# A change to a kernel

A Trainium2 kernel in Tile for eight cores. Each change is traced through the code before it is run; then its result is given, and at the end why.

## The inputs

From the reference program:

~~~python
D_MODEL = 1024
BATCH = 1
SEQ = 2048
DEPTH = 1
N_MIXERS = 4
EPS = 1e-6
D_FF = 4 * D_MODEL
A_CHUNK = 128
A_GROUPS = 8
A_WIDTH = D_MODEL
A_GDIM = A_WIDTH // A_GROUPS
B_WIDTH = D_MODEL
B_KSIZE = 3
C_WINDOWS = (2, 4, 8, 16)
C_GROUPS = len(C_WINDOWS)
C_GDIM = D_MODEL // C_GROUPS
D_HEADS = 16
D_LAT = 128
D_VDIM = D_MODEL // D_HEADS
D_IDX_HEADS = 8
D_IDX_DIM = 64
D_TOPK_MAX = 256
D_QBLOCK = 128
D_SPLITS = (D_HEADS * D_LAT,
            D_HEADS * D_LAT + D_LAT,
            D_HEADS * D_LAT + D_LAT + D_IDX_HEADS * D_IDX_DIM,
            D_HEADS * D_LAT + D_LAT + D_IDX_HEADS * D_IDX_DIM + D_IDX_DIM)
D_IN_COLS = D_SPLITS[-1] + D_IDX_HEADS
kernel_name = "hybrid_interleaved_sgu_conv_pool_dsa"
_drawn_inputs = setup_float32
def setup_float32(seed: int = 0) -> dict:
    key = jax.random.key(0)
    ks = iter(jax.random.split(key, 32))
    nA, nB, nC, nD = _type_counts()
    f32 = jnp.float32
    def nrm(shape, scale):
        return jax.random.normal(next(ks), shape, f32) * scale
    def gain(shape):
        return 1.0 + 0.02 * jax.random.normal(next(ks), shape, f32)
    return {
        "x": jax.random.normal(next(ks), (BATCH, SEQ, D_MODEL), f32),
        "norm_mix_g": gain((DEPTH, D_MODEL)),
        "norm_mlp_g": gain((DEPTH, D_MODEL)),
        "final_g": gain((D_MODEL,)),
        "a_w_in": nrm((nA, D_MODEL, 2 * A_WIDTH), D_MODEL ** -0.5),
        "a_v_g": gain((nA, A_WIDTH)),
        "a_w_s": nrm((nA, A_GROUPS, A_CHUNK, A_CHUNK), A_CHUNK ** -0.5),
        "a_b_s": gain((nA, A_GROUPS, A_CHUNK)),
        "a_w_out": nrm((nA, A_WIDTH, D_MODEL), A_WIDTH ** -0.5),
        "b_w_in": nrm((nB, D_MODEL, 3 * B_WIDTH), D_MODEL ** -0.5),
        "b_conv_w": nrm((nB, B_KSIZE, 1, B_WIDTH), B_KSIZE ** -0.5),
        "b_w_out": nrm((nB, B_WIDTH, D_MODEL), B_WIDTH ** -0.5),
        "c_w_in": nrm((nC, D_MODEL, D_MODEL), D_MODEL ** -0.5),
        "c_w_grp": nrm((nC, C_GROUPS, C_GDIM, C_GDIM), C_GDIM ** -0.5),
        "c_scale": gain((nC, D_MODEL)),
        "d_w_in": nrm((nD, D_MODEL, D_IN_COLS), D_MODEL ** -0.5),
        "d_kv_g": gain((nD, D_LAT)),
        "d_w_uv": nrm((nD, D_HEADS, D_LAT, D_VDIM), D_LAT ** -0.5),
        "d_w_out": nrm((nD, D_HEADS * D_VDIM, D_MODEL), (D_HEADS * D_VDIM) ** -0.5),
        "mlp_w1": nrm((DEPTH, D_MODEL, D_FF), D_MODEL ** -0.5),
        "mlp_w2": nrm((DEPTH, D_FF, D_MODEL), D_FF ** -0.5),
    }
def setup_float32(seed=0):
    import zlib
    import numpy as np
    out = dict(_drawn_inputs(seed))
    spreads = {}
    factors = {'norm_mix_g': 3.306,
     'norm_mlp_g': 12.53,
     'final_g': 9.009,
     'a_v_g': 26.976,
     'a_b_s': 18.958}
    for name, (base, spread) in spreads.items():
        noise = np.random.default_rng([zlib.crc32(name.encode()), seed]).standard_normal(out[name].shape)
        drawn = base * np.exp(spread * noise) if base else spread * noise
        out[name] = __import__('jax').numpy.asarray(drawn.astype(out[name].dtype))
    for name, factor in factors.items():
        out[name] = (out[name] * factor).astype(out[name].dtype)
    return out
def setup_inputs():
    return {k: jnp.asarray(v).astype(jnp.bfloat16) for k, v in setup_float32(0).items()}
~~~

## The kernel

This version passes the check below.

~~~python
from concourse import mybir, bass
from concourse.libnrt import PhysicalAddress, get_dma_mask_from_physical, logical_to_physical_core_id
from concourse.masks import make_identity
BF = mybir.dt.bfloat16
F32 = mybir.dt.float32
F32R = mybir.dt.float32r
ACT = mybir.ActivationFunctionType
ALU = mybir.AluOpType
EPS = 1e-6
ENG = mybir.EngineType
N_ARMS = 128
PIECES = [(0, 64, 2), (64, 32, 4), (96, 32, 4)]
def input_shard_spec():
    return {"x": (None, ("core_a", "core_b", "hbm"), None)}
def kernel(tc, ins, outs):
    nc = tc.nc
    x = ins["x"][0]
    w_in = ins["a_w_in"][0]
    w_s = ins["a_w_s"][0]
    w_out = ins["a_w_out"][0]
    w1 = ins["mlp_w1"][0]
    w2 = ins["mlp_w2"][0]
    out = outs[0][0]
    pid = nc.sync.partition_id()
    with (
        tc.sbuf_pool(name="w", bufs=22) as wp,
        tc.sbuf_pool(name="c", bufs=1) as cp,
        tc.sbuf_pool(name="a", bufs=1) as ap,
        tc.psum_pool(name="ps", bufs=1) as pp,
    ):
        def mm_ps():
            return pp.tile([128, 512], F32, name="mm", tag="bank", bufs=8)
        def tr_ps(n=4):
            return pp.tile([128, n, 128], BF, name="tr", tag="bank", bufs=8)
        small = cp.tile([8, 128], BF, name="small")
        small2 = cp.tile([128, 128], BF, name="small2")
        nc.gpsimd.dma_start(out=small[:], in_=ins["norm_mix_g"][0].rearrange("(k p) -> k p", p=128))
        w_in_r = w_in.rearrange("(k p) c -> p k c", p=128)
        vblk, ublk, oblk, w1blk, w2blk = [], [], [], [], []
        for b in range(4):
            vblk.append(wp.tile([128, 2, 1024], BF, name="wblk"))
        def load_v(e, k, c=slice(0, 1024)):
            e.dma_start(out=vblk[k // 2][:, k % 2, c], in_=w_in_r[:, k, 1024 + c.start:1024 + c.stop])
        H = [slice(0, 512), slice(512, 1024)]
        xTr = [ap.tile([128, 8, 128], BF, name=f"xTr{t}") for t in range(2)]
        fgp = {}
        ws = cp.tile([128, 8, 128], BF, name="ws", tag="ws")
        wsT = cp.tile([128, 8, 128], BF, name="wsT")
        bB = cp.tile([128, 8, 128], BF, name="bB")
        with tc.manual_schedule(engines={ENG.SP}):
            def load_xT(t, k0, k1):
                nc.sync.dma_start_transpose(out=xTr[t][:, k0:k1, :], in_=x[128 * t:128 * t + 128, 128 * k0:128 * k1])
            load_xT(0, 0, 4)
            load_v(nc.scalar, 0, slice(0, 512))
            load_v(nc.scalar, 0, slice(512, 1024))
            load_xT(1, 0, 4)
            for k in range(1, 3):
                load_v(nc.scalar, k)
            load_xT(0, 4, 8)
            for k in range(3, 5):
                load_v(nc.scalar, k)
            load_xT(1, 4, 6)
            load_v(nc.sync, 5)
            load_xT(1, 6, 8)
            for k in range(6, 8):
                load_v(nc.sync, k)
            nc.scalar.preload_act_table(ACT.Gelu_apprx_tanh)
            for i in range(4):
                t_ = wp.tile([128, 8, 256], BF, name="wblk")
                nc.sync.dma_start(out=t_[:], in_=w_in_r[:, :, i * 256:(i + 1) * 256])
                ublk.append(t_)
                if i == 2:
                    nc.sync.dma_start(out=bB[:], in_=ins["a_b_s"][0].partition_broadcast(128))
                if i == 1:
                    nc.sync.dma_start_transpose(out=ws[:].rearrange("s g t -> s (g t)").unsqueeze(1), in_=w_s.rearrange("g t s -> (g t) s"))
            w_out_r = w_out.rearrange("(k p) c -> p k c", p=128)
            for b in range(4):
                t_ = wp.tile([128, 2, 1024], BF, name="wblk")
                for i in range(2 if b == 3 else 1):
                    n = 1 if b == 3 else 2
                    nc.sync.dma_start(out=t_[:, i:i + n, :], in_=w_out_r[:, 2 * b + i:2 * b + i + n, :])
                oblk.append(t_)
            w1_r = w1.rearrange("(k p) c -> p k c", p=128)
            for b in range(16):
                t_ = wp.tile([128, 8, 256], BF, name="wblk")
                nc.sync.dma_start(out=t_[:], in_=w1_r[:, :, b * 256:(b + 1) * 256])
                w1blk.append(t_)
        fg = cp.tile([128, 1024], BF, name="fg")
        fgp[2] = cp.tile([128, 512], BF, name="fgp2", tag="ws")
        fgp[4] = cp.tile([128, 256], BF, name="fgp4")
        warm = cp.tile([128, 512], BF, name="warm")
        nc.vector.memset(warm[:], 0.0)
        nc.vector.memset(small2[:], 0.0)
        ident = cp.tile([128, 128], BF, name="ident")
        make_identity(nc, ident[:])
        triu = cp.tile([128, 128], BF, name="triu")
        nc.gpsimd.memset(triu[:], 1.0)
        nc.gpsimd.affine_select(out=triu[:], in_=triu[:], compare_op=ALU.is_ge, fill=0.0, base=0,
                                pattern=[[1, 128]], channel_multiplier=-1)
        with tc.manual_schedule(engines={ENG.Pool}):
            for j, g in ((8, "a_v_g"), (0, "norm_mlp_g")):
                nc.gpsimd.dma_start(out=small2[j:j + 8, :], in_=ins[g][0].rearrange("(k p) -> k p", p=128))
        mhalf = cp.tile([128, 2], F32, name="mhalf")
        nc.vector.memset(mhalf[:], -0.5)
        epst = cp.tile([128, 1], F32, name="epst")
        nc.vector.memset(epst[:], EPS)
        pair, pairb = {}, {}
        for h_ in (2, 4):
            n = 128 // h_
            m = cp.tile([128, 128], BF, name=f"pairb{h_}")
            nc.gpsimd.tensor_copy(m[:, 0:n], ident[:, 0:n])
            for h in range(1, h_):
                nc.gpsimd.tensor_tensor(m[:, 0:n], m[:, 0:n], ident[:, n * h:n * h + n], ALU.add)
            for h in range(1, h_):
                nc.gpsimd.tensor_copy(m[:, n * h:n * h + n], m[:, 0:n])
            pairb[h_] = m
            pair[h_] = cp.tile([128, 128], F32, name=f"pair{h_}")
            nc.gpsimd.tensor_copy(pair[h_][:], m[:])
        junk = cp.tile([128, 1024], BF, name="junk")
        junkv = cp.tile([128, 512], BF, name="junkv")
        def rstd_of(ms, name, ms2=None):
            r = ap.tile([128, 1], F32, name=name)
            bias = epst
            if ms2 is not None:
                bias = ap.tile([128, 1], F32, name=name + "e")
                nc.vector.tensor_scalar(bias[:], ms, EPS, None, ALU.add)
                ms = ms2
            nc.scalar.activation(r[:], ms, ACT.Sqrt, bias=bias[:])
            nc.vector.reciprocal(r[:], r[:])
            return r
        xTa = ap.tile([128, 8, 2, 128], BF, name="xTa")
        xT = [xTa[:, :, t, :] for t in range(2)]
        junk4 = ap.tile([128, 4, 512], BF, name="junk4", tag="x1T")
        un = ap.tile([128, 2, 2, 256], F32, name="un", tag="x1T")
        usT = [ap.tile([128, 8, 128], BF, name=f"usT{t}") for t in range(2)]
        uT = ap.tile([128, 8, 2, 128], BF, name="uT", tag="uT")
        sT = [ap.tile([128, 8, 128], BF, name=f"sT{t}", tag=f"p{t}") for t in range(2)]
        ones = cp.tile([128, 128], BF, name="ones")
        nc.vector.memset(ones[:], 1.0)
        ones32 = cp.tile([128, 128], F32, name="ones32")
        nc.vector.memset(ones32[:], 1.0)
        x1T = ap.tile([128, 8, 2, 128], BF, name="x1T", tag="x1T")
        smT = cp.tile([128, 3, 8], F32, name="smT")
        v = [ap.tile([128, 1024], BF, name=f"v{t}", tag=f"p{t}") for t in range(2)]
        vh = [ap.tile([128, 1024], BF, name=f"vh{t}", tag=f"q{t}") for t in range(2)]
        x1 = ap.tile([128, 1024], BF, name="x1r")
        x1p = [ap.tile([128, 1024 // H_], BF, name=f"x1p{p}") for p, (_, _, H_) in enumerate(PIECES)]
        x1Tb = [ap.tile([128, 8, 128], BF, name=f"x1Tb{t}", tag=f"q{t}") for t in range(2)]
        x1P = ap.tile([128, 8, 128], BF, name="x1P", tag="p1")
        PJ = [(0, 4), (4, 2), (6, 2)]
        rr2 = [None, None]
        order = tc.manual_schedule(engines={ENG.PE, ENG.DVE, ENG.Activation, ENG.Pool})
        with order:
            wps = mm_ps()
            def warm_pe(n, cols=512):
                for _ in range(n):
                    nc.tensor.matmul(wps[:, 0:cols], warm[:, 0:128], warm[:, 0:cols], start=True, stop=True)
            warm_pe(5)
            def small_T():
                ps = mm_ps()
                nc.tensor.matmul(ps[:, 0:16], small2[:], ident[:, 0:16], start=True, stop=True)
                nc.vector.tensor_copy(smT[:, 1:3, :].rearrange("p j k -> p (j k)"), ps[:, 0:16])
            def transposes(src):
                out_ = []
                for i in range(2):
                    ps = tr_ps()
                    for k in range(4):
                        nc.tensor.transpose(ps[:, k, :], src[:, (4 * i + k) * 128:(4 * i + k + 1) * 128], ident[:])
                    out_.append(ps)
                return out_
            sq1 = ap.tile([128, 8, 2, 128], BF, name="sq1", tag="uT")
            sqa = ap.tile([128, 2, 2, 128], BF, name="sqa")
            sqb = ap.tile([128, 2, 2, 128], BF, name="sqb")
            def sq_add(o, a, b):
                nc.vector.tensor_tensor(o, a, b, ALU.add)
            def xg1(t, k, g=None):
                g = smT[:, 0, :] if g is None else g
                nc.vector.tensor_scalar(xTa[:, k, t, :], xTr[t][:, k, :], g[:, k:k + 1], None, ALU.mult)
            def sq_x(t, k0, k1):
                nc.scalar.activation(sq1[:, k0:k1, t, :], xTr[t][:, k0:k1, :], ACT.Square, scale=1.0 / 32.0)
            def ws_T():
                nc.vector.tensor_tensor(wsT[:], ws[:], triu[:].unsqueeze(1).to_broadcast([128, 8, 128]), ALU.mult)
            vps = [[mm_ps() for _ in range(2)] for _ in range(2)]
            def do_v(t, k, cs=(0, 1)):
                for c in cs:
                    nc.tensor.matmul(vps[t][c][:], xTa[:, k, t, :], vblk[k // 2][:, k % 2, H[c]], start=k == 0, stop=k == 7)
            gps = mm_ps()
            nc.tensor.matmul(gps[:, 0:8], small[:], ident[0:8, 0:8], start=True, stop=True)
            warm_pe(1, 256)
            for k in range(4):
                xg1(0, k, gps)
            nc.vector.tensor_copy(smT[:, 0, :], gps[:, 0:8])
            for t in range(2):
                sq_x(t, 0, 4)
            for k in range(4):
                xg1(1, k)
            for k in range(2):
                do_v(0, k)
                do_v(1, k)
            sq_x(0, 4, 8)
            for k in range(4, 8):
                xg1(0, k)
            sq_x(1, 4, 6)
            xg1(1, 4)
            xg1(1, 5)
            sq_add(sqa[:], sq1[:, 0:2, :, :], sq1[:, 2:4, :, :])
            sq_add(sqa[:, 0], sqa[:, 0], sqa[:, 1])
            sq_add(sqb[:, :, 0, :], sq1[:, 4:6, 0, :], sq1[:, 6:8, 0, :])
            sq_add(sqb[:, 0, 0, :], sqb[:, 0, 0, :], sqb[:, 1, 0, :])
            sq_add(sqb[:, 0, 1, :], sq1[:, 4, 1, :], sq1[:, 5, 1, :])
            for k in range(2, 6):
                for t in range(2):
                    do_v(t, k)
            sq_x(1, 6, 8)
            xg1(1, 6)
            xg1(1, 7)
            sq_add(sqa[:, 0], sqa[:, 0], sqb[:, 0])
            small_T()
            ms1 = mm_ps()
            for t in range(2):
                sqs = [sqa[:, 0, t, :]] + [sq1[:, k, t, :] for k in range(6, 8) if t == 1]
                for i, sq_ in enumerate(sqs):
                    nc.tensor.matmul(ms1[:, t:t + 1], sq_, ones[:, 0:1], start=i == 0, stop=i == len(sqs) - 1)
            rs1 = ap.tile([128, 2], F32, name="rs1")
            nc.vector.tensor_scalar(rs1[:], ms1[:, 0:2], EPS, None, ALU.add)
            nc.gpsimd.tensor_tensor(rs1[:], rs1[:], mhalf[:], ALU.pow)
            rstd1 = [rs1[:, 0:1], rs1[:, 1:2]]
            dg = ap.tile([128, 2, 128], F32, name="dg")
            for t in range(2):
                nc.vector.tensor_scalar(dg[:, t, :], ident[:], rstd1[t], None, ALU.mult)
            do_v(0, 6)
            do_v(1, 6)
            do_v(0, 7)
            do_v(1, 7)
            rBp = mm_ps()
            nc.tensor.matmul(rBp[:, 0:256], ones32[:].bitcast(F32R), dg[:].rearrange("p t n -> p (t n)").bitcast(F32R), start=True, stop=True)
            rB = ap.tile([128, 256], F32, name="rB")
            nc.vector.tensor_copy(rB[:], rBp[:, 0:256])
            msv = ap.tile([128, 2, 2], F32, name="msv")
            for t in range(2):
                for c in range(2):
                    nc.scalar.activation(v[t][:, H[c]], vps[t][c][:], ACT.Gelu_apprx_tanh, scale=rstd1[t])
                    if t and c:
                        nc.scalar.activation(junk4[:, 3, :], v[t][:, H[c]], ACT.Square, scale=1.0 / 32.0, accum_out=msv[:, c, t:t + 1])
                    else:
                        nc.vector.scalar_tensor_tensor(junk4[:, 2 * t + c, :], v[t][:, H[c]], 1.0 / 1024.0, v[t][:, H[c]], ALU.mult,
                                                       ALU.mult, accum_out=msv[:, c, t:t + 1])
            sv = ap.tile([128, 2], F32, name="sv")
            nc.vector.scalar_tensor_tensor(sv[:], msv[:, 0, :], EPS, msv[:, 1, :], ALU.add, ALU.add)
            nc.gpsimd.tensor_tensor(sv[:], sv[:], mhalf[:], ALU.pow)
            ws_T()
            def do_vh(t):
                nc.vector.tensor_scalar(vh[t][:], v[t][:], sv[:, t:t + 1], None, ALU.mult)
            def do_u(j, halves=(0, 1)):
                ps = ups[j] if j in ups else mm_ps()
                for i in halves:
                    for k in range(8):
                        nc.tensor.matmul(ps[:, i * 256:(i + 1) * 256], ublk[j][:, k, i * 128:(i + 1) * 128],
                                         xTa[:, k, :, :].rearrange("p a b -> p (a b)"), start=k == 0, stop=k == 7)
                ups[j] = ps
            ups = {}
            def u_ev(j):
                ps = ups[j]
                nc.vector.tensor_tensor(un[:, j % 2, :, :], ps[:].rearrange("p (i n) -> p i n", i=2),
                                        rB[:].unsqueeze(1).to_broadcast([128, 2, 256]), ALU.mult)
                nc.scalar.activation(uT[:, 2 * j:2 * j + 2, :, :].rearrange("p g t n -> p (g t n)"),
                                     un[:, j % 2, :, :].rearrange("p i n -> p (i n)"), ACT.Gelu_apprx_tanh)
            def s_mm(t):
                out_ = []
                for i in range(2):
                    ps = mm_ps()
                    for j in range(4):
                        g = 4 * i + j
                        nc.tensor.matmul(ps[:, j * 128:(j + 1) * 128], vh[t][:, g * 128:(g + 1) * 128], wsT[:, g, :],
                                         start=True, stop=True)
                    out_.append(ps)
                return out_
            def s_ev(t, ps, g0, g1):
                for g in range(g0, g1):
                    nc.vector.scalar_tensor_tensor(sT[t][:, g, :], ps[g // 4][:, (g % 4) * 128:(g % 4 + 1) * 128],
                                                   smT[:, 2, g:g + 1], bB[:, g, :], ALU.mult, ALU.add)
            def do_us(t, g0, g1):
                nc.vector.tensor_tensor(usT[t][:, g0:g1, :], sT[t][:, g0:g1, :], uT[:, g0:g1, t, :], ALU.mult)
            ms2 = ap.tile([128, 1], F32, name="ms2")
            def do_wout(t):
                ps = [mm_ps(), mm_ps()]
                for k in range(8):
                    for j in range(8):
                        nc.tensor.matmul(ps[j // 4][:, (j % 4) * 128:(j % 4 + 1) * 128], oblk[k // 2][:, k % 2, j * 128:(j + 1) * 128],
                                         usT[t][:, k, :], start=k == 0 and j % 4 == 0, stop=k == 7 and j % 4 == 3)
                for i in range(2):
                    ks = slice(4 * i, 4 * i + 4)
                    nc.vector.tensor_tensor(x1Tb[t][:, ks, :], ps[i][:].rearrange("c (k n) -> c k n", k=4), xTr[t][:, ks, :], ALU.add)
                    for k in range(4 * i, 4 * i + 4):
                        if i == 0:
                            nc.scalar.activation(x1T[:, k, t, :], x1Tb[t][:, k, :], ACT.Copy, scale=smT[:, 1, k:k + 1])
                        else:
                            nc.vector.tensor_scalar(x1T[:, k, t, :], x1Tb[t][:, k, :], smT[:, 1, k:k + 1], None, ALU.mult)
            def do_x1P():
                for p, (r0, n, H_) in enumerate(PIECES):
                    j0, J = PJ[p]
                    nc.vector.tensor_copy(x1P[:, j0:j0 + J, :].rearrange("c j (h n) -> c h j n", h=H_),
                                          x1Tb[1][:, :, r0:r0 + n].rearrange("c (h j) n -> c h j n", h=H_))
            def do_ms2():
                nc.scalar.activation(junk[:], x1[:], ACT.Square, scale=1.0 / 32.0, accum_out=ms2[:])
                for p, (r0, n, H_) in enumerate(PIECES):
                    w = 1024 // H_
                    nc.scalar.activation(junk[:, 0:w], x1p[p][:], ACT.Square, scale=1.0 / 32.0, accum_out=ms2p[:, p:p + 1])
            ms2p = ap.tile([128, 3], F32, name="ms2p")
            rr2p = ap.tile([128, 3], F32, name="rr2p")
            def pair_sum(ps, ms, H):
                nc.tensor.matmul(ps, pair[H][:].bitcast(F32R), ms.bitcast(F32R), start=True, stop=True)
            hl2 = ap.tile([128, 2, 3], BF, name="hl2")
            def do_rr2_p(stage):
                if stage == 0:
                    nc.vector.tensor_copy(hl2[:, 0, :], ms2p[:])
                    nc.vector.tensor_tensor(hl2[:, 1, :], ms2p[:], hl2[:, 0, :], ALU.subtract)
                    return
                ps = mm_ps()
                for H, c in ((2, slice(0, 1)), (4, slice(1, 3))):
                    for i in range(2):
                        nc.tensor.matmul(ps[:, c], pairb[H][:], hl2[:, i, c], start=i == 0, stop=i == 1)
                nc.vector.tensor_scalar(inv_rr2[:], ps[:, 0:3], EPS, None, ALU.add)
                nc.vector.reciprocal(rr2p[:], inv_rr2[:])
                nc.vector.tensor_scalar(rr2s[:], rr2p[:, 2:3], 1.0 / 32.0, None, ALU.mult)
            inv_rr2 = ap.tile([128, 3], F32, name="inv_rr2")
            rr2s = ap.tile([128, 1], F32, name="rr2s")
            def do_rr2():
                r = ap.tile([128, 1], F32, name="rr20")
                nc.vector.tensor_scalar(r[:], ms2[:], EPS, None, ALU.add)
                nc.vector.reciprocal(r[:], r[:])
                rr2[0] = r
            do_u(0)
            do_u(1)
            do_u(2, (0,))
            u_ev(0)
            do_vh(0)
            do_vh(1)
            u_ev(1)
            sps0 = s_mm(0)
            do_u(2, (1,))
            sps1 = s_mm(1)
            s_ev(0, sps0, 0, 4)
            do_us(0, 0, 4)
            u_ev(2)
            do_u(3)
            s_ev(0, sps0, 4, 8)
            do_us(0, 4, 6)
            s_ev(1, sps1, 0, 2)
            u_ev(3)
            s_ev(1, sps1, 2, 4)
            do_us(0, 6, 8)
            do_us(1, 0, 4)
            s_ev(1, sps1, 4, 8)
            do_us(1, 4, 8)
            do_wout(0)
            do_wout(1)
            do_x1P()
            with tc.manual_schedule(engines={ENG.SP}):
                nc.sync.dma_start_transpose(out=x1[:].rearrange("n (k c) -> n k c", c=128), in_=x1Tb[0][:].rearrange("c k n -> c (k n)"))
                for p in range(3):
                    j0, J = PJ[p]
                    nc.sync.dma_start_transpose(out=x1p[p][:].rearrange("q (j c) -> q j c", c=128),
                                                in_=x1P[:, j0:j0 + J, :].rearrange("c j q -> c (j q)"))
                w2_r = w2.rearrange("(k p) c -> p k c", p=128)
                for b in range(16):
                    t_ = wp.tile([128, 2, 1024], BF, name="wblk")
                    for k in (range(2) if b >= 10 else (slice(0, 2),)):
                        ks = k if isinstance(k, slice) else slice(k, k + 1)
                        nc.sync.dma_start(out=t_[:, ks, :], in_=w2_r[:, 2 * b + ks.start:2 * b + ks.stop, :])
                    w2blk.append(t_)
                nc.sync.dma_start(out=fg[:], in_=ins["final_g"][:].partition_broadcast(128))
                for H_, t_ in fgp.items():
                    nc.sync.dma_start(out=t_[:], in_=ins["final_g"][:].rearrange("(h w) -> h w", h=H_).unsqueeze(1).to_broadcast([H_, 128 // H_, 1024 // H_]))
            aT = ap.tile([128, 32, 2, 128], BF, name="aT")
            aps = {}
            def up(b, t):
                if b not in aps:
                    aps[b] = mm_ps()
                for j in range(2):
                    for k in range(8):
                        w = w1blk[b][:, k, j * 128:(j + 1) * 128]
                        if t is None:
                            nc.tensor.matmul(aps[b][:, j * 256:(j + 1) * 256], w,
                                             x1T[:, k, :, :].rearrange("p a b -> p (a b)"), start=k == 0, stop=k == 7)
                        else:
                            o = j * 256 + t * 128
                            nc.tensor.matmul(aps[b][:, o:o + 128], w, x1T[:, k, t, :], start=k == 0, stop=k == 7)
            def sq(b):
                rl = ap.tile([128, 512], BF, name="rl", bufs=3)
                nc.scalar.activation(rl[:], aps[b][:], ACT.Relu)
                nc.vector.tensor_tensor(aT[:, 2 * b:2 * b + 2, :, :].rearrange("p j t n -> p (j t n)"), rl[:], rl[:], ALU.mult)
            up(0, 0)
            up(1, 0)
            up(2, 0)
            up(3, 0)
            for b in range(4):
                up(b, 1)
                sq(b)
            for b in range(4, 16):
                up(b, None)
                sq(b)
                if b == 12:
                    do_ms2()
                    do_rr2()
                    do_rr2_p(0)
                elif b == 14:
                    do_rr2_p(1)
            nc.scalar.preload_act_table(ACT.Sqrt)
            ev = ap.tile([128, 8, 1024], BF, name="every")
            LANDS = [[(1, 8)], [(1, 8)], [(1, 3), (3, 7), (7, 8)]]
            evs = ap.tile([128, 7, 1024], BF, name="everys")
            evp = [[evs[t0:t0 + n, r0 - 1:r1 - 1, :] for r0, r1 in LANDS[p]] for p, (t0, n, _) in enumerate(PIECES)]
            mine = [ap.tile([128, 1024 // H], BF, name=f"mine{p}") for p, (_, _, H) in enumerate(PIECES)]
            xgl = ap.tile([128, 256], BF, name="xgl")
            x2 = ap.tile([128, 1024], F32, name="x2", tag="x1T")
            xg = ap.tile([128, 1024], F32, name="xg", tag="uT")
            ms3 = ap.tile([128, 2], F32, name="ms3")
            ms3p = ap.tile([128, 3, 2], F32, name="ms3p")
            r3p = ap.tile([128, 3], F32, name="r3p")
            def send(cc, parts, groups, local):
                for arm in tc.SwitchCoreId([ENG.Pool], n=N_ARMS):
                    node, rank = arm.node_id_4, arm.logical % 8
                    if rank == 0:
                        cc.wait_entry_barrier(synchronizes=[g[3] for g in groups])
                        for r0, r1, sem, land in groups:
                            total = 0
                            for r in range(r0, r1):
                                src = logical_to_physical_core_id(arm.logical + r, node)
                                total += get_dma_mask_from_physical(src, arm.pa.phys).bit_count()
                            cc.wait_inc(sem, total, acquire=[land])
                    else:
                        dst = logical_to_physical_core_id(arm.logical - rank, node)
                        pa = PhysicalAddress.from_phys(dst, node_id=node)
                        sem = next(g[2] for g in groups if g[0] <= rank < g[1])
                        pieces = [([src_ap], [bass.Dst(dst_of(rank), rid=pa.rid, pnc=pa.pnc, write_sem=sem.sem)])
                                  for dst_of, src_ap in parts]
                        mask = get_dma_mask_from_physical(arm.pa.phys, dst)
                        cc.remote_dma_fused([bass.RemoteDMATransfer(dma_engine_mask=mask, pieces=pieces)], local_sem=local)
                        cc.wait_inc(local, mask.bit_count(), acquire_for_writing=[src_ap for _, src_ap in parts])
            out_t = out.rearrange("(r t p) f -> t p r f", t=2, p=128)
            out_r = out.rearrange("(r t) f -> t r f", r=8)
            def down_p(p, c, nch, k0, k1, ps):
                r0, n, H = PIECES[p]
                w = 1024 // H
                cw = w // nch
                for k in range(k0, k1):
                    for q in range(0, 128, 32):
                        h, r = q // n, r0 + q % n
                        nc.tensor.matmul(ps[q:q + 32, 0:cw], aT[:, k, 1, r:r + 32],
                                         w2blk[k // 2][:, k % 2, h * w + c * cw:h * w + c * cw + cw],
                                         start=k == 0 and p < 2, stop=k == 31, tile_position=(0, q))
            hl = [ap.tile([128, 2], BF, name=f"hl{p}") for p in range(2)]
            def split(p):
                ms = ms3p[:, p, 0:1]
                nc.vector.tensor_copy(hl[p][:, 0:1], ms)
                nc.vector.tensor_tensor(hl[p][:, 1:2], ms, hl[p][:, 0:1], ALU.subtract)
            def tile_sum(ps, p, H):
                for q in range(0, 128, 32):
                    for i in range(2):
                        nc.tensor.matmul(ps[q:q + 32, :], pairb[H][:, q:q + 32], hl[p][:, i:i + 1], start=i == 0, stop=i == 1,
                                         tile_position=(0, q))
            xs = ap.tile([128, 256], BF, name="xs", tag="p0")
            def make_xs():
                nc.vector.tensor_scalar(xs[:], x1p[2][:], inv_rr2[:, 2:3], None, ALU.mult)
            def evac_last(ps):
                nc.scalar.activation(junk[:, 0:256], ps[:, 0:256], ACT.Square, scale=rr2s[:], accum_out=ms3p[:, 2, 0:1])
                nc.vector.scalar_tensor_tensor(xgl[:], ps[:, 0:256], rr2p[:, 2:3], fgp[4][:], ALU.mult, ALU.mult)
            def evac_p(p, c, nch, ps):
                cw = 1024 // PIECES[p][2] // nch
                cs = slice(c * cw, c * cw + cw)
                o = 512 * (p % 2)
                x2p, xgp = x2[:, o:o + 512], xg[:, o:o + 512]
                nc.vector.scalar_tensor_tensor(x2p[:, cs], ps[:, 0:cw], rr2p[:, p:p + 1], x1p[p][:, cs], ALU.mult, ALU.add)
                nc.scalar.activation(junk[:, cs], x2p[:, cs], ACT.Square, scale=1.0 / 32.0, accum_out=ms3p[:, p, c:c + 1])
                nc.vector.tensor_tensor(xgp[:, cs], x2p[:, cs], fgp[PIECES[p][2]][:, cs], ALU.mult)
            def norm_p(p, nch):
                r0, n, H = PIECES[p]
                w = 1024 // H
                ps = mm_ps()
                if p < 2:
                    tile_sum(ps[:, 0:1], p, H)
                if p == 2:
                    pair_sum(ps[:, 0:1], ms3p[:, p, 0:1], H)
                    r = r3p[:, p:p + 1]
                    nc.scalar.activation(r, ps[:, 0:1], ACT.Sqrt, bias=epst[:])
                    nc.vector.reciprocal(r, r)
                    nc.vector.tensor_scalar(mine[p][:], xgl[:], r, None, ALU.mult)
                    return
                r = r3p[:, p:p + 1]
                nc.scalar.activation(r, ps[:, 0:1], ACT.Sqrt, bias=epst[:])
                nc.vector.reciprocal(r, r)
                xgp = xg[:, 512 * (p % 2):512 * (p % 2) + w]
                m = mine[p][:]
                nc.scalar.activation(m[:, 0:w // 2], xgp[:, 0:w // 2], ACT.Copy, scale=r)
                nc.vector.tensor_scalar(m[:, w // 2:w], xgp[:, w // 2:w], r, None, ALU.mult)
            def store_mine(p, e, c):
                r0, n, H = PIECES[p]
                e.dma_start(out=out_r[128 + r0:128 + r0 + n, 0, :].rearrange("n (h w) -> h n w", h=H), in_=mine[p][:], cond=c)
            def store_p(p):
                r0, n, _ = PIECES[p]
                for (a, b), t in zip(LANDS[p], evp[p]):
                    nc.sync.dma_start(out=out_r[128 + r0:128 + r0 + n, a:b, :], in_=t, cond=pid == 0)
            pid_act = nc.scalar.partition_id()
            with tc.collective(replica_groups=[list(range(8))], shared_outs=[ev[:, 1:8, :]] + [evs[:]], sems=6) as cc:
                yps = [mm_ps(), mm_ps()]
                for k in range(32):
                    for c in range(2):
                        nc.tensor.matmul(yps[c][:], aT[:, k, 0, :], w2blk[k // 2][:, k % 2, H[c]], start=k == 0, stop=k == 31)
                for c in range(2):
                    ps = yps[c]
                    nc.vector.scalar_tensor_tensor(x2[:, H[c]], ps[:], rr2[0][:], x1[:, H[c]], ALU.mult, ALU.add)
                    nc.scalar.activation(junk[:, H[c]], x2[:, H[c]], ACT.Square, scale=1.0 / 32.0, accum_out=ms3[:, c:c + 1])
                    nc.vector.tensor_tensor(xg[:, H[c]], x2[:, H[c]], fg[:, H[c]], ALU.mult)
                r3 = rstd_of(ms3[:, 0:1], "rstd3", ms3[:, 1:2])
                nc.scalar.activation(ev[:, 0, H[0]], xg[:, H[0]], ACT.Copy, scale=r3[:])
                nc.vector.tensor_scalar(ev[:, 0, H[1]], xg[:, H[1]], r3[:], None, ALU.mult)
                nc.sync.dma_start(out=out_t[0][:, 0, :], in_=ev[:, 0, :], cond=pid == 0)
                send(cc, [(lambda r: ev[:, r, :], ev[:, 0, :])], [(1, 8, cc.sems[0], ev[:, 1:8, :])], cc.sems[0])
                nc.sync.dma_start(out=out_t[0][:, 1:8, :], in_=ev[:, 1:8, :], cond=pid == 0)
                def finish_p(p, nch):
                    norm_p(p, nch)
                    r0, n, H = PIECES[p]
                    w = 1024 // H
                    def dst_of(h):
                        return lambda r: evs[r0:r0 + n, r - 1, w * h:w * h + w]
                    groups = [(a, b, cc.sems[1 + p + i], evp[p][i]) for i, (a, b) in enumerate(LANDS[p])]
                    if p < 2:
                        store_mine(p, nc.sync, pid == 0)
                    send(cc, [(dst_of(h), mine[p][n * h:n * h + n, :]) for h in range(H)], groups, cc.sems[0])
                    store_p(p)
                    if p == 2:
                        store_mine(p, nc.scalar, pid_act == 0)
                NCH = [2, 1, 1]
                make_xs()
                for p in range(3):
                    for c in range(NCH[p]):
                        ps = mm_ps()
                        if p == 2:
                            for q in range(0, 128, 32):
                                nc.tensor.matmul(ps[q:q + 32, 0:256], ident[:, q:q + 32], xs[:], start=True, stop=False, tile_position=(0, q))
                        down_p(p, c, NCH[p], 0, 14, ps)
                        if p and c == 0:
                            finish_p(p - 1, NCH[p - 1])
                        down_p(p, c, NCH[p], 14, 32, ps)
                        if p == 2:
                            evac_last(ps)
                        else:
                            evac_p(p, c, NCH[p], ps)
                    if p < 2:
                        if NCH[p] == 2:
                            nc.vector.tensor_tensor(ms3p[:, p, 0:1], ms3p[:, p, 0:1], ms3p[:, p, 1:2], ALU.add)
                        split(p)
                finish_p(2, NCH[2])
~~~

## The check

Each version is built for the chip and then run in the instruction-level simulator with its race detector on. The run must end, and the outputs must be finite and agree with the reference within bounds. A version can fail by a data race, a semaphore race, a deadlock, NaN or inf, wrong values, a read of memory that it has not written, or a refusal by the build. The simulator fills memory that was never written with NaN and refuses most reads of bytes that still belong to an earlier tile. Tile gives a tile its slot at its first write; tiles of one tag take their slots in the order in which the code first writes them, while other ready work may be reordered; a deadlock over slots is found when the kernel is built.

## Change 1, to the kernel above

~~~diff
--- before.py
+++ after.py
@@ -56,14 +56,13 @@
             load_xT(1, 0, 4)
             for k in range(1, 3):
                 load_v(nc.scalar, k)
-            load_xT(0, 4, 8)
+            load_xT(0, 4, 6)
             for k in range(3, 5):
                 load_v(nc.scalar, k)
             load_xT(1, 4, 6)
             load_v(nc.sync, 5)
+            load_xT(0, 6, 8)
             load_xT(1, 6, 8)
-            for k in range(6, 8):
-                load_v(nc.sync, k)
             nc.scalar.preload_act_table(ACT.Gelu_apprx_tanh)
             for i in range(4):
                 t_ = wp.tile([128, 8, 256], BF, name="wblk")
@@ -116,6 +115,9 @@
             pairb[h_] = m
             pair[h_] = cp.tile([128, 128], F32, name=f"pair{h_}")
             nc.gpsimd.tensor_copy(pair[h_][:], m[:])
+        with tc.manual_schedule(engines={ENG.Pool}):
+            for k in range(6, 8):
+                load_v(nc.gpsimd, k)
         junk = cp.tile([128, 1024], BF, name="junk")
         junkv = cp.tile([128, 512], BF, name="junkv")
         def rstd_of(ms, name, ms2=None):
@@ -197,17 +199,16 @@
             for k in range(2):
                 do_v(0, k)
                 do_v(1, k)
-            sq_x(0, 4, 8)
-            for k in range(4, 8):
-                xg1(0, k)
-            sq_x(1, 4, 6)
-            xg1(1, 4)
-            xg1(1, 5)
+            for t in range(2):
+                sq_x(t, 4, 6)
+                xg1(t, 4)
+                xg1(t, 5)
             sq_add(sqa[:], sq1[:, 0:2, :, :], sq1[:, 2:4, :, :])
             sq_add(sqa[:, 0], sqa[:, 0], sqa[:, 1])
-            sq_add(sqb[:, :, 0, :], sq1[:, 4:6, 0, :], sq1[:, 6:8, 0, :])
-            sq_add(sqb[:, 0, 0, :], sqb[:, 0, 0, :], sqb[:, 1, 0, :])
-            sq_add(sqb[:, 0, 1, :], sq1[:, 4, 1, :], sq1[:, 5, 1, :])
+            sq_x(0, 6, 8)
+            xg1(0, 6)
+            xg1(0, 7)
+            sq_add(sqb[:, 0], sq1[:, 4, :, :], sq1[:, 5, :, :])
             for k in range(2, 6):
                 for t in range(2):
                     do_v(t, k)
@@ -218,7 +219,7 @@
             small_T()
             ms1 = mm_ps()
             for t in range(2):
-                sqs = [sqa[:, 0, t, :]] + [sq1[:, k, t, :] for k in range(6, 8) if t == 1]
+                sqs = [sqa[:, 0, t, :]] + [sq1[:, k, t, :] for k in range(6, 8)]
                 for i, sq_ in enumerate(sqs):
                     nc.tensor.matmul(ms1[:, t:t + 1], sq_, ones[:, 0:1], start=i == 0, stop=i == len(sqs) - 1)
             rs1 = ap.tile([128, 2], F32, name="rs1")
@@ -365,7 +366,7 @@
                 w2_r = w2.rearrange("(k p) c -> p k c", p=128)
                 for b in range(16):
                     t_ = wp.tile([128, 2, 1024], BF, name="wblk")
-                    for k in (range(2) if b >= 10 else (slice(0, 2),)):
+                    for k in (range(2) if b >= 9 else (slice(0, 2),)):
                         ks = k if isinstance(k, slice) else slice(k, k + 1)
                         nc.sync.dma_start(out=t_[:, ks, :], in_=w2_r[:, 2 * b + ks.start:2 * b + ks.stop, :])
                     w2blk.append(t_)
~~~

### Trace

1. The diff, hunk by hunk.
- Hunk 1a: `load_xT(0, 4, 8)` becomes `load_xT(0, 4, 6)`; a later `load_xT(0, 6, 8)` follows `load_v(nc.sync, 5)`. Buffer `xTr[0]`, chunks 4..7, queue SP.
- Hunk 1b: `load_v(nc.sync, k)` for k = 6, 7 leaves SP. Buffer `vblk[3]`.
- Hunk 2: the same two loads go to `nc.gpsimd` inside a `manual_schedule(engines={ENG.Pool})` block, after the `pair`/`pairb` loop.
- Hunk 3: squares and gains of chunks 4..7 are reordered; `sqb` is now one add of `sq1[:, 4]` and `sq1[:, 5]` into `sqb[:, 0]`.
- Hunk 4: the `ms1` matmul list takes chunks 6 and 7 for both t.
- Hunk 5: w2 block 9 is split into two DMAs. Pool tag `wblk`.

2. Coverage of `xTr`. For t = 0 the loads are 0..4, 4..6, 6..8; for t = 1 they are 0..4, 4..6, 6..8. All eight chunks of both are written. `load_xT(0, 6, 8)` reads `x[0:128, 768:1024]` into `xTr[0][:, 6:8, :]`, the same form as the existing `load_xT(1, 6, 8)`. The source has 128 rows and 256 columns of 2-byte data, meeting the transpose constraints in the Trainium skill's DMA page. This closes.

3. Do two transposing streams overlap? All `dma_start_transpose` calls are on `nc.sync`. The moved gpsimd loads are plain copies, and that page says that a transpose next to ordinary DMAs needs nothing. `collective` traffic begins far later and is unchanged. Closed.

4. Slots for `wblk`: 22 buffers. Is the first-write order changed so that a cycle forms? The `vblk` tiles are created first, but a slot is given at the first write. `vblk[0]` is first written by `load_v(nc.scalar, 0, ...)`, `vblk[1]` by k = 2, `vblk[2]` by k = 4 on scalar, and `vblk[3]` formerly by k = 6 on sync, before the four `ublk`.
Now, in code order, the writes are vblk 0, 1, 2, then 4 ublk, 4 oblk, and 16 w1blk, then `vblk[3]` in the Pool block. Counting: 3 + 4 + 4 + 16 = 27 tiles of one tag come before `vblk[3]`, which is the 28th. There are 22 slots.

5. What does the 23rd tile need? Tiles 1..3 are vblk 0..2, 4..7 ublk, 8..11 oblk, and 12..27 w1blk[0..15]. Tile 22 is w1blk[10]. Tile 23, w1blk[11], needs a slot freed by one of the earlier tiles, the earliest candidates being vblk[0..2].
When is `vblk[0]` released? Its last readers are `do_v(t, 0)` and `do_v(t, 1)`, before anything reading `vblk[3]`. `vblk[1]` is read by k = 2, 3 and `vblk[2]` by k = 4, 5, also before k = 6. So three slots come free without `vblk[3]`: w1blk[11], [12] and [13] can take them. That accounts for 25 tiles.

6. Tile 26, w1blk[14], then needs another slot. The remaining holders are ublk[0..3], oblk[0..3] and w1blk. The earliest released is `ublk[0]`, after `do_u(0)`. On PE, under `order = tc.manual_schedule(engines={ENG.PE, ...})`, the code order puts `do_v(0, 6)`, `do_v(1, 6)`, `do_v(0, 7)`, `do_v(1, 7)` before `do_u(0)`.
`do_v(0, 6)` reads `vblk[3][:, 0, ...]`. Its slot, as the 28th first write, comes after tiles 26 and 27. Tile 26 waits on `do_u(0)`; `do_u(0)` waits in PE order on `do_v(0, 6)`; `do_v(0, 6)` waits on the load of `vblk[3]`; that load waits, by tag order, on tile 26.

7. Is that tag order really in force across queues? The stated rule is that tiles of one tag are first written in the order in which the code writes them. The SP block is textually first: the loop `for b in range(16): t_ = wp.tile([128, 8, 256], BF, name="wblk")` ends before `fg = cp.tile(...)`, and the Pool block stands after `pair`. Being on another engine does not exempt it. `vblk.append(wp.tile(..., name="wblk"))` passes the name `wblk`, likely the tag, and `t_` tiles carry `name="wblk"` too. A single shared tag fits `bufs=22`: with vblk, ublk, oblk and w1blk at 4 KiB per partition, 22 slots are 88 KiB.

8. Could tags be separate for `vblk` and the others? If the tag were the variable name `t_`, every later use still passes `name="wblk"`, an explicit name chosen identical in all five places. Under separate tags, each with 22 bufs, `t_` alone would take 88 KiB and a four-tile group would also reserve 22 slots: 176 KiB in total. `ap` holds `aT` 16 KiB, `every` 16 KiB, `everys` 14 KiB and more than 30 KiB besides, which would pass the 208 KiB left on trn2. So the passing code shares one tag.

9. Was the passing order free of this cycle? There `vblk[3]` was tile 4, w1blk[11] was the 23rd and waited on `vblk[0]`. The last four w1 blocks numbered 24..27, and tile 28 was `w2blk[0]`. Tiles 23..26 reuse vblk 0..3, tile 27 reuses ublk[0]; no reader of `vblk[3]` waited for a later tile. The change creates the dependency.

10. Remaining places. The `sq` sums: `sqa[:, 0]` holds chunks 0..3 in two halves, 0+2 and 1+3, then their sum; `sqb[:, 0]` holds 4+5 for both t; `sq_add(sqa[:, 0], sqa[:, 0], sqb[:, 0])` adds them; the matmul list adds chunks 6 and 7 for both t. Each chunk counts once. `sqb[:, 1]` is no longer read or written.
`sq_x(1, 6, 8)` and `xg1(1, 6)`, `xg1(1, 7)` stay before `ms1`; `sq_x(0, 6, 8)` and its gains precede `do_v(0, 6)`. Matmul flags follow `len(sqs) - 1` = 2, with start only at i = 0. Values are right.

11. The w2 split at b = 9: k = 0 and 1 give `t_[:, 0:1, :]` with rows 18..19 and `t_[:, 1:2, :]` with 19..20; the slices cover block 9. Closed. The gpsimd load has matching bf16 dtypes on both sides, so no cast arises.

12. Weighing. Sums, transposes and the w2 split hold. The moved `load_v(nc.gpsimd, k)` for k = 6, 7 makes `vblk[3]` the 28th first write of a tag with 22 slots, with only three slots releasable before its readers run on PE. The cycle through w1blk[14], `do_u(0)`, `do_v(0, 6)` and `vblk[3]` holds on every schedule that keeps the tag's write order, and is met at the build. A deadlock is the forecast.

Verdict before the run: it deadlocks (chance of passing: 6 in 100).

### Result

The version deadlocked.

~~~text
concourse.bass_interp.DeadlockException: Deadlock detected!
Tile wblk_183 (needed by I-184, InstDMACopy from kernel.py::85) is waiting for a slot of tag 'wblk' (without tag= or offset=, a tile's tag is its name) of pool 'w' (bufs=22); all of that tag's slots are held by wblk_136, wblk_138, wblk_141, wblk_144, wblk_146, wblk_148, wblk_150, wblk_152, wblk_155, wblk_157, wblk_159, wblk_161, wblk_163, wblk_165, wblk_167, wblk_169, wblk_171, wblk_173, wblk_175, wblk_177, wblk_179, wblk_181.
If the tiles on a line above must be live at the same time, raise bufs= for their tag or give some of them another tag.
Core 0, ins I-186, InstDMACopy from kernel.py::85 deadlocked waiting for instruction I-184, InstDMACopy from kernel.py::85 to start in instruction I-186
Core 0, ins I-229, InstDMACopy from kernel.py::43 deadlocked waiting for instruction I-186, InstDMACopy from kernel.py::85 to start in instruction I-229
Core 0, ins I-230, InstDMACopy from kernel.py::43 deadlocked waiting for instruction I-229, InstDMACopy from kernel.py::43 to start in instruction I-230
Core 0, ins I-230, InstDMACopy from kernel.py::43 deadlocked waiting for instruction I-186, InstDMACopy from kernel.py::85 to start in instruction I-230
Core 0, ins I-344, InstMatmult from kernel.py::188 deadlocked waiting for instruction I-229, InstDMACopy from kernel.py::43 to complete in instruction I-344
Core 0, ins I-345, InstMatmult from kernel.py::188 deadlocked waiting for instruction I-229, InstDMACopy from kernel.py::43 to complete in instruction I-345
Core 0, ins I-345, InstMatmult from kernel.py::188 deadlocked waiting for instruction I-344, InstMatmult from kernel.py::188 to start in instruction I-345
Core 0, ins I-346, InstMatmult from kernel.py::188 deadlocked waiting for instruction I-345, InstMatmult from kernel.py::188 to start in instruction I-346
Core 0, ins I-347, InstMatmult from kernel.py::188 deadlocked waiting for instruction I-229, InstDMACopy from kernels/tile_own_0c6
~~~

## Trying a fix

Step 6 holds. `wblk_183` is `w1blk[14]`, written by I-184; I-186 loads `w1blk[15]`. I-229 and I-230 are the loads of `vblk[3]`, which I-344 awaits. Moving the Pool block before the `ublk` loop restores `vblk[3]` as fourth first write.

~~~diff
--- before.py
+++ after.py
@@ -64,4 +64,6 @@
             load_xT(0, 6, 8)
             load_xT(1, 6, 8)
+            for k in range(6, 8):
+                load_v(nc.gpsimd, k)
             nc.scalar.preload_act_table(ACT.Gelu_apprx_tanh)
             for i in range(4):
@@ -116,7 +118,4 @@
             pair[h_] = cp.tile([128, 128], F32, name=f"pair{h_}")
             nc.gpsimd.tensor_copy(pair[h_][:], m[:])
-        with tc.manual_schedule(engines={ENG.Pool}):
-            for k in range(6, 8):
-                load_v(nc.gpsimd, k)
         junk = cp.tile([128, 1024], BF, name="junk")
         junkv = cp.tile([128, 512], BF, name="junkv")
~~~

With `vblk[3]` as tile 4, tiles 23 to 26 reuse the four `vblk` slots and tile 27 that of `ublk[0]`, as in the passing version, so no reader of `vblk[3]` waits on itself. The loads stay on `nc.gpsimd` but leave the manual Pool order; their place there is then the scheduler's. That freedom and a fault in the regrouped squares, unseen so far because the build stopped, are the small remaining risks. Chance of passing: 89 in 100.

The patched version was refused by the build.

~~~text
[INTERNAL_ERROR] [NCC_INLA001] Unhandled exception with message: === BIR verification failed ===
Reason: Instruction output is consumed by FP32r matmult I-350 but is not rounded to FP32r
Instruction: I-339
Opcode: TensorScalarPtr
Instruction Source: (TensorScalarPtr: I-339)Source Kernel "test_kernel:timed_kernel"File "kernel.py",line 230
~~~

### A second try, on top of the first

The run shows that the slot deadlock is gone; the build now refuses something that the deadlock had hidden. Counted from the hunk headers, line 230 of the patched file is `nc.vector.tensor_scalar(dg[:, t, :], ident[:], rstd1[t], None, ALU.mult)`, so I-339 writes `dg` as plain `F32`. I-350 is then the matmul into `rBp`, which reads those words through `bitcast(F32R)`; a bitcast rounds nothing. The passing version holds the same pair, so likely the changed instruction order lets the verifier find it. Here the writer can round or the reader can take fp32. Reading fp32 also keeps `rB` more exact. `pair_sum` has the same form over `pair[H]` and `ms3p`, and is mended alike.

~~~diff
--- before.py
+++ after.py
@@ -234,5 +234,5 @@
             do_v(1, 7)
             rBp = mm_ps()
-            nc.tensor.matmul(rBp[:, 0:256], ones32[:].bitcast(F32R), dg[:].rearrange("p t n -> p (t n)").bitcast(F32R), start=True, stop=True)
+            nc.tensor.matmul(rBp[:, 0:256], ones32[:], dg[:].rearrange("p t n -> p (t n)"), start=True, stop=True)
             rB = ap.tile([128, 256], F32, name="rB")
             nc.vector.tensor_copy(rB[:], rBp[:, 0:256])
@@ -310,5 +310,5 @@
             rr2p = ap.tile([128, 3], F32, name="rr2p")
             def pair_sum(ps, ms, H):
-                nc.tensor.matmul(ps, pair[H][:].bitcast(F32R), ms.bitcast(F32R), start=True, stop=True)
+                nc.tensor.matmul(ps, pair[H][:], ms, start=True, stop=True)
             hl2 = ap.tile([128, 2, 3], BF, name="hl2")
             def do_rr2_p(stage):
~~~

No matmul reads fp32r any more, so no writer owes that rounding. Both outputs keep their shapes, 256 columns and 1 column of one bank, and their values can only come closer to the reference. No tile, slot or semaphore is added. What remains is whether the fp32 form builds in these places and whether the run that follows, not yet seen, is free of races after the reordered loads and squares. Chance of passing: 80 in 100.

The patched version passed the check.

With both patches in, the check finds no deadlock, refusal, race or value out of bounds; the run was not made on a chip. Both faults are cured; given up are the loads' manual Pool order and the fp32r reads. Not shown: why `dg` was refused only now (the changed instruction order is a guess), whether change 1 alone, without the deadlock, would have been refused too, and whether `pair_sum` needed its hunk. "their values can only come closer to the reference" is unproven: the check tests bounds, not closeness.

## Why change 1 failed

The rule stated under "The check" decides the first fault: tiles of one tag are first written in code order. Before the change, `load_v(nc.sync, k)` for 6 and 7 stood ahead of the `ublk` loop, so `vblk[3]` was the fourth of its tag. The second rule comes from the build's message: a `tensor_scalar` output that an FP32r matmul consumes must be written rounded to FP32r. Nothing printed shows what spared `dg` before.

On a chip. The build stops while the instructions are being ordered, so no program exists and nothing reaches a chip.

The trace in hindsight. The forecast was right, and step 6 decided it. The printed part of the message names the chain from the `do_v` matmuls to the missing slot; the link through `do_u(0)` comes from the PE order in the code. The message also settles the doubt in steps 7 and 8 about one shared tag.

Step 9 is false: "w1blk[11] was the 23rd" and "The last four w1 blocks numbered 24..27, and tile 28 was `w2blk[0]`". With four `vblk` first, `w1blk[0]` is the 13th, so `w1blk[10]` is the 23rd, `w1blk[11]` the 24th, the last four are 25 to 28, and `w2blk[0]` is the 29th. Its conclusion, that no reader of `vblk[3]` waited for a later tile there, stands.

Step 10's sums are borne out by the patched version, which keeps them and passes. The refusal of `dg` was seen by no step; it showed once the deadlock was gone.

To carry over. When a load that first writes a tile is moved past other first writes of the same tag, renumber that tag's first writes against `bufs` and check that no read which must free a slot for the moved tile, or for a tile written before it, itself waits on the moved tile, through engine order or any other wait.
